# A change to a kernel

A Trainium2 kernel in raw Bass. Each change is traced through the code before it is run; then its result is given, and at the end why.

## The inputs

From the reference program:

~~~python
D_MODEL = 1024
BATCH = 1
SEQ = 256
DEPTH = 1
MIX_WIDTH = D_MODEL
RWKV_WIDTH = MIX_WIDTH // 2
POOL_WIDTH = MIX_WIDTH - RWKV_WIDTH
HEAD_SIZE = 64
N_HEADS = RWKV_WIDTH // HEAD_SIZE
D_DECAY_LORA = max(32, int(round(1.8 * RWKV_WIDTH ** 0.5 / 32)) * 32)
D_AAA_LORA = max(32, int(round(1.8 * RWKV_WIDTH ** 0.5 / 32)) * 32)
D_GATE_LORA = max(32, int(round(0.6 * RWKV_WIDTH ** 0.8 / 32)) * 32)
POOL_WINDOWS = (2, 4, 8, 16)
N_POOL_GROUPS = len(POOL_WINDOWS)
POOL_GROUP = POOL_WIDTH // N_POOL_GROUPS
D_FF = 256 * ((8 * D_MODEL // 3 + 255) // 256)
SPLIT_SIZES = (RWKV_WIDTH, RWKV_WIDTH, RWKV_WIDTH, D_DECAY_LORA, D_AAA_LORA, D_GATE_LORA, POOL_WIDTH)
RWKV_COLS = sum(SPLIT_SIZES[:6])
IN_COLS = sum(SPLIT_SIZES)
RMS_EPS = 1e-6
GN_EPS = 64e-5
L2_EPS = 1e-12
MIX_WIDTH_2 = D_MODEL
HEAD_DIM = 64
SWA_Q_HEADS = 8
SWA_KV_HEADS = 2
SWA_GROUP = SWA_Q_HEADS // SWA_KV_HEADS
WINDOW = 128
BLOCK = 128
DIFF_HEADS = 4
DIFF_VDIM = 2 * HEAD_DIM
Q_BLOCK = 128
def setup_inputs(seed=0):
    out = dict(first_inputs(seed))
    for name, value in second_inputs(seed + 1).items():
        if name != "x":
            out[name + "_2"] = value
    return out
def setup_inputs(seed=0):
    import zlib
    import numpy as np
    out = dict(_drawn_inputs(seed))
    spreads = {}
    factors = {'w_lora_up': 5.965,
     'a0': 3.165,
     'ln_b': 2.758,
     'g_mix_2': 3.094,
     'sinks_2': 8.0,
     'g_diff_2': 5.406,
     'g_cross_2': 8.0,
     'g_mem_2': 8.0,
     'g_mlp_2': 9.703,
     'g_final_2': 7.953}
    for name, (base, spread) in spreads.items():
        noise = np.random.default_rng([zlib.crc32(name.encode()), seed]).standard_normal(out[name].shape)
        drawn = base * np.exp(spread * noise) if base else spread * noise
        out[name] = __import__('jax').numpy.asarray(drawn.astype(out[name].dtype))
    for name, factor in factors.items():
        out[name] = (out[name] * factor).astype(out[name].dtype)
    return out
~~~

## The kernel

This version passes the check below. Parts that the changes do not touch are left out, as marked.

~~~python
import math
from contextlib import ExitStack
import numpy as np
import concourse.bass as bass
from concourse import mybir
F32 = mybir.dt.float32
F32R = mybir.dt.float32r
I32 = mybir.dt.int32
ALU = mybir.AluOpType
ACT = mybir.ActivationFunctionType
AX_X = mybir.AxisListType.X
P = 128
D = 1024
T = 256
NT = T // P
KC = D // P
RW = 512
NF = RW // P
FF = 2816
FC = FF // P
# ... lines 21 to 35 left out
RING = 6
LEAD = 4
B_FFN1 = 0
B_WIN = B_FFN1 + 3 * FC
N_WIN = 18
B_WOUT = B_WIN + N_WIN
# ... lines 42 to 46 left out
B_WOUT2 = B_WIN2 + N_WIN2
B_CQ = B_WOUT2 + KC
B_CO = B_CQ + KC
# ... lines 50 to 60 left out
N_VEC = _at
# ... lines 62 to 102 left out
def build(nc, t, out):
    ctx = ExitStack()
    with ctx:
        def sb(name, shape, dt=F32):
            return ctx.enter_context(nc.sbuf_tensor(name, shape, dt))
# ... lines 108 to 110 left out
        X = sb("X", [P, NT, D])
        XT = sb("XT", [P, KC, 2 * T], F32R)
        H = sb("H", [P, 3, 2 * T], F32R)
        CON = sb("CON", [P, N_CONST])
        VEC = sb("VEC", [P, P])
# ... lines 116 to 121 left out
        PS = [ctx.enter_context(nc.psum_tensor(f"ps{i}", [P, 512], F32)) for i in range(8)]
# ... lines 123 to 129 left out
        def con(name, rows=P):
            a, n = CONST_COLS[name]
            return CON[0:rows, a:a + n]
        def vec(name, i=0):
            c = VEC_ROWS[name] + i
            return VEC[:, c:c + 1]
        ident = con("ident")
        DIAG = ar(0, NT, P)
        GL, GS, SG, UL, US, HS = (ar(2048 + 768 * k, 3, T) for k in range(6))
# ... lines 139 to 144 left out
        SS, MS, RR = SMALL[:, 328:330], SMALL[:, 332:334], SMALL[:, 334:336]
        RFAC = SMALL[:, 380:382]
        RMEM = SMALL[:, 382:384]
# ... lines 148 to 177 left out
        PP = ar(EX + 2852, NF, PAD + T)
        PB = [ar(EX + 1312, NF, PAD + T), ar(1024 * 10, NF - 1, PAD + T)]
# ... lines 180 to 237 left out
        def sems(names):
            return [ctx.enter_context(nc.semaphore(n)) for n in names.split()]
        unit_used, quarter_used, hi_ready, lo_ready = \
            sems("unit_used quarter_used hi_ready lo_ready")
# ... lines 242 to 244 left out
        vec_tp, vec_ready, ss, rms, xn, tp, xt_hi = \
            sems("vec_tp vec_ready ss rms xn tp xt_hi")
        xt_ready, x_upd, rrb_mm, rrb_ready, fac_ready = \
            sems("xt_ready x_upd rrb_mm rrb_ready fac_ready")
        g_low, g_raw, g_sum, silu, u_low, u_sum, h_val, h_hi, h_ready = \
            sems("g_low g_raw g_sum silu u_low u_sum h_val h_hi h_ready")
# ... lines 251 to 264 left out
        mean_mm, gd_ready, var_mm, gn_inv, gn_mm, gn_std, bias_ready, gain_ready, y_val, y_hi, yt_ready = \
            sems("mean_mm gd_ready var_mm gn_inv gn_mm gn_std bias_ready gain_ready y_val y_hi yt_ready")
# ... lines 267 to 277 left out
        x_in = [ctx.enter_context(nc.semaphore(f"x_in{i}")) for i in range(NT)]
# ... lines 279 to 289 left out
        NTP = {"ffn1": 0, "mix": 1, "ffn2": 2, "mem": 3, "mix2": 4, "cross": 5, "mlp": 6}
        UPD = {"mix": 1, "ffn2": 2, "mix2": 4, "cross": 5, "mlp": 6}
        RRB_N = {"ffn1": 1, "mix": 2, "ffn2": 3, "mem": 4, "mix2": 5}
# ... lines 293 to 295 left out
                ("diff", 0, [0, 2, 4, 6]), ("diff", 0, [1, 3, 5, 7])]
        BLOCKS = [[(j, m, kb) for m in range(2) for kb in range(2)] for j in range(4)] + \
                 [[(j, m, 0) for m in range(4)] for j in (4, 5)] + \
                 [[(j, m, kb) for m in range(2) for kb in range(2)] for j in (6, 8)] + \
# ... lines 300 to 306 stand in the diff
        ORDER = list(range(6, 12)) + list(range(6))
        GROUPS = [6, 7, 8, 0, 1, 2, 3, 4, 5]
        BLOCK_AT = {b: (g, i) for g, bs in enumerate(BLOCKS) for i, b in enumerate(bs)}
        @block.sync
        def _(sp):
            def load(n, dn, src):
                if n >= RAW:
                    sp.wait_ge(lo_ready, n - RAW + 1 + dn)
                dst = raw[:, n % RAW, :]
                if len(src.shape) == 3:
                    dst = dst.rearrange("p (c n) -> p c n", c=src.shape[1])
                sp.dma_start(dst, src).then_inc(raw_full[n % RAW], 16)
            def cols(name, lo=None):
                v = t[name][0].rearrange("(c p) n -> p c n", p=P)
                return v[:, :, lo:lo + P] if lo is not None else v
            def rows(name):
                return t[name][0].rearrange("(j p) n -> p j n", p=P)
            sp.dma_start(CON[:, 0:N_FIRST], t["consts"][:, 0:N_FIRST]).then_inc(const_in, 16)
            sp.dma_start(FIRST, t["ffn1_norm"][0].rearrange("(a b) -> a b", b=P)).then_inc(first_in, 16)
            for tt in range(NT):
                sp.dma_start(X[:, tt, :], t["x"][0, tt * P:(tt + 1) * P, :]).then_inc(x_in[tt], 16)
            for n in range(RAW):
                load(n, 0, cols(("ffn1_w_gate", "ffn1_w_up")[n % 2], (n // 2) * P))
            def load_ffn(b, pre, first):
                g, u, d = pre + "_w_gate", pre + "_w_up", pre + "_w_down"
# ... lines 332 to 338 stand in the diff
                            if m == 0:
                                src = cols(u)[:, :, bass.ds(i * (2 * P) + (k + 1) * P, P)]
                            elif m == 1:
                                src = rows(d)[:, bass.ds(i * 2 + k, 1), :]
# ... lines 343 to 351 stand in the diff
            for i, c in enumerate((4, 5, 6, 7, 0, 1, 2, 3)):
                load(B_WOUT + i, 0, rows("w_out")[:, c:c + 1, :])
            load_ffn(B_FFN2, "ffn2", False)
            sp.wait_ge(x_upd, 4 * 2)
            sp.dma_start(GFIN, t["final_norm"].rearrange("(a n) -> a n", a=1).broadcast_to([P,
                D])).then_inc(gain_in, 16)
            sp.dma_start(MEMX, t["mem_2"][0].rearrange("(a p) n -> p a n", p=P)).then_inc(mem_in, 16)
            for i in range(N_CKV):
                load(B_CKV + i, 0, cols("w_ckv_2", i * P))
            for i in range(N_WIN2):
                load(B_WIN2 + i, 0, cols("w_in_2", i * P))
# ... lines 363 to 369 left out
            up, down = cols("w_up_2"), rows("w_down_2")
# ... lines 371 to 377 left out
            sp.wait_ge(x_upd, 4 * 5)
            sp.dma_start(GFIN, t["g_final_2"].rearrange("(a n) -> a n", a=1).broadcast_to([P,
                D])).then_inc(gain_in, 16)
            for tt in range(NT):
                sp.wait_ge(x_upd, 4 * 8 - 2 + 2 * tt)
                sp.dma_start(out[0, tt * P:(tt + 1) * P, :], X[:, tt, :]).then_inc(out_done, 16)
            sp.wait_ge(out_done, 32)
        @block.tensor
        def _(pe):
            def mm(o, st, mv, start=True, stop=True):
                return pe.matmul(o, st, mv, start=start, stop=stop, skip_group_check=True)
            def a_unit(n, dn, bank, after=None):
# ... lines 390 to 397 stand in the diff
                last.then_inc(unit_used, 1)
            def a_unit_summed(n, bank, after=None):
# ... lines 400 to 407 stand in the diff
                    last = mm(bank[:, 0:T], wlo[:, s, cs], XT[:, c, 0:T], start=False, stop=(c == KC - 1))
                last.then_inc(unit_used, 1)
            def row_scale(bank, q):
                if q == 1:
                    pe.wait_ge(warm_set, 2)
                pe.wait_ge(xn, q)
                mm(bank[:, 0:T], ONES, DIAG.rearrange("p a b -> p (a b)")).then_inc(rrb_mm, 1)
            def b_half(n, dn, act, tt, start=False, stop=False):
                pe.wait_ge(lo_ready, n + 1 + dn)
                s = n % RING
                hi = act[:, tt * P:(tt + 1) * P]
                lo = act[:, T + tt * P:T + (tt + 1) * P]
                for st, wt, a, z in ((hi, whi, start, False), (hi, wlo, False, False), (lo, whi, False, stop)):
                    for h in range(2):
                        last = mm(PS[2 * tt + h][:, :], st, wt[:, s, 512 * h:512 * h + 512], start=a, stop=z)
                if tt == NT - 1:
                    last.then_inc(unit_used, 1)
                return last
            def b_unit(n, dn, act, start=False):
                for tt in range(NT):
                    b_half(n, dn, act, tt, start)
            def b_banks(n, act, tt, quarters):
                pe.wait_ge(lo_ready, n + 1)
                s = n % RING
                hi = act[:, tt * P:(tt + 1) * P]
                lo = act[:, T + tt * P:T + (tt + 1) * P]
                for h in range(2):
                    ws = slice(512 * h, 512 * h + 512)
                    bank = PS[2 * tt + h]
                    mm(bank[:, :], hi, whi[:, s, ws], start=False, stop=False)
                    mm(bank[:, :], hi, wlo[:, s, ws], start=False, stop=False)
                    last = mm(bank[:, :], lo, whi[:, s, ws], start=False, stop=True)
                    if h < quarters:
                        last.then_inc(quarter_used, 1)
                return last
# ... lines 443 to 465 stand in the diff
                    if J + j >= 2:
                        pe.wait_ge(h_ready, J + j - 1 + dj)
                    a_unit(b + n, dn, PS[4 + j % 2], after)
                    a_unit(b + n + 1, dn, PS[6 + j % 2])
                def down(j, n, dn=0, dj=0, **k):
                    pe.wait_ge(h_ready, J + j + 1 + dj)
                    b_unit(b + n, dn, H[:, j % 2, :], **k)
                gate_up(0, 0, after=("ffn1", "ffn2")[f])
                row_scale(PS[0], RRB_N[("ffn1", "ffn2")[f]])
# ... lines 475 to 496 stand in the diff
                    pe.wait_ge(lora_act, 4)
                    if f >= 2:
                        pe.wait_ge(sa_done, f - 1)
# ... lines 500 to 506 left out
                for i in range(N_WIN):
# ... lines 508 to 512 left out
                    if i == 4:
                        pe.wait_ge(rrb_ready, RRB_N["mix"])
# ... lines 515 to 571 left out
                def tiles(p):
# ... lines 573 to 669 left out
                def fill_in():
                    nonlocal fill
                    n, tt = fill // 2, fill % 2
                    pe.wait_ge(yt_ready, max(n + 1, 2 * tt + 2))
# ... lines 674 to 744 left out
                deviations(1)
                for c in range(4):
                    pe.wait_ge(yt_ready, 4 + 1)
                    if c < 3:
# ... lines 749 to 760 stand in the diff
                    k = i - KC
                    if k >= 2:
                        pe.wait_ge(ct_ev, k - 1)
                    for tt in range(NT):
                        last = pe.transpose(PS[6 + i % 2][:, tt * P:(tt + 1) * P], CTM[:, i % 2, tt * P:(tt + 1) * P],
                                            ident)
                    last.then_inc(ct_mm, 1)
                for i in range(N_CKV):
                    if i == 2:
                        pe.wait_ge(x_upd, 4 * 3)
                    if i >= 4:
                        pe.wait_ge(c_sum, i - 3)
                    a_unit(B_CKV + i, 0, PS[Q_BANKS[i % 4]], None if i else "mem")
                    if i == 1:
                        row_scale(PS[6], RRB_N["mem"])
                    if i == 8:
                        pe.wait_ge(rrb_ready, RRB_N["mem"])
                        row_scale(PS[6], RRB_N["mix2"])
                    if i - 1 == KC:
                        pe.wait_ge(rrb_ready, RRB_N["mix2"])
                    if i - 1 >= KC:
# ... lines 782 to 788 stand in the diff
                        if i >= 4:
                            pe.wait_ge(q_sum, i - 3)
                        a_unit(B_WIN2 + i, 0, PS[Q_BANKS[i % 4]], None if i else "mix2")
                    k = i - 1
# ... lines 793 to 795 left out
                    if k == 5 or k >= 14:
                        if n_vt >= 2:
                            pe.wait_ge(vt_ev, n_vt - 1)
                        for tt in range(NT):
                            last = pe.transpose(PS[7 - 4 * (n_vt % 2)][:, tt * P:(tt + 1) * P], QKV[:, k, tt * P:(tt + 1) * P], ident)
# ... lines 801 to 877 left out
                for n in range(NT):
                    pe.wait_ge(od_norm, n + 1)
                for b in range(2):
                    for h in (2 * b, 2 * b + 1):
                        for n in range(NT):
# ... lines 883 to 896 stand in the diff
                    a_unit(B_CQ + i, 0, PS[C_BANKS[i % 4]], None if i else "cross")
                    if i == 0:
                        pe.wait_ge(x_upd, 4 * 5)
                for j in range(4):
# ... lines 901 to 909 left out
                for h in range(4):
                    pe.wait_ge(cp_ready, 3 + h // 2)
                    for kb in range(2):
                        for n in range(NT):
# ... lines 914 to 917 left out
                for h in range(4):
                    pe.wait_ge(pt_ev, 9 + h + 1)
                    for d in range(2):
                        for kb in range(2):
                            last = mm(PS[4 + h][:, d * T:(d + 1) * T], CVT[:, kb, h * 2 * P + d * P:h * 2 * P + (d + 1) * P],
# ... lines 923 to 934 stand in the diff
                        pe.wait_ge(r_ready, j - 2 + dj)
                    a_unit(B_MLP + n, dn, PS[4 + j % 3], after)
                def down(j, n, dn=0, dj=0, **k):
                    pe.wait_ge(r_ready, j + 1 + dj)
                    b_unit(B_MLP + n, dn, H[:, j % 3, :], **k)
                up(0, 0, after="mlp")
                up(1, 1)
                down(0, 2, start=True)
                up(2, 3)
                down(1, 4)
                up(3, 5)
                down(2, 6)
                with pe.Fori(0, 9) as i:
                    for k in range(3):
                        up(4 + k, 7 + 2 * k, i * 6, i * 3)
                        down(3 + k, 8 + 2 * k, i * 6, i * 3)
                up(31, 61)
                down(30, 62)
                pe.wait_ge(r_ready, FC2)
                b_last(B_MLP + 63, H[:, 31 % 3, :])
            pe.wait_ge(const_in, 16)
# ... lines 956 to 973 stand in the diff
        def _(act):
            def split_hi(n, i=None):
                c = 16 * (n // RAW + 1)
                act.wait_ge(raw_full[n % RAW], c if i is None else i * (16 * RING // RAW) + c)
                if n >= RING:
                    act.wait_ge(unit_used, n - RING + 1 if i is None else i * RING + (n - RING + 1))
                act.activation(whi[:, n % RING, :], raw[:, n % RAW, :], ACT.Copy).then_inc(hi_ready, 1)
            splits = Count()
            def split_to(n):
                while splits.n < min(n, N_UNITS):
                    split_hi(splits.n)
                    splits.next()
            def norm_sums(q, src, upd, tiles=range(NT)):
                if q and 0 in tiles:
                    act.activation(SMALL[:, 346 + q:347 + q], con("eps"), ACT.Sqrt)
                for tt in tiles:
                    if upd:
                        act.wait_ge(x_upd, 4 * (upd - 1) + 2 * tt + 2)
                    if q == 0:
                        act.wait_ge(x_in[tt], 16)
                    if q + tt:
                        act.wait_ge(ss, 2 * q + tt)
                    act.activation(SQJ, src[:, tt, :], ACT.Square, accum_out=SS[:, tt:tt + 1]).then_inc(ss, 1)
                    act.wait_ge(ss, 2 * q + tt + 1)
                    act.activation(MS[:, tt:tt + 1], SS[:, tt:tt + 1], ACT.Sqrt, scale=1.0 / D,
                                   bias=con("eps" if q in RMS_NORMS else "eps_block")).then_inc(rms, 1)
            def row_scale(dst, bank, q):
# ... lines 1001 to 1021 stand in the diff
                            split_hi(n, i)
                            if i is None:
                                splits.n = n + 1
                    if j < FC - 1:
                        next_split(0)
                    act.wait_ge(unit_used, b + n_gate + 1 + dn)
                    if J + j >= 2:
                        act.wait_ge(g_raw, J + j - 1 + dj)
                    act.activation(GL[:, q, :], PS[4 + q][:, T:2 * T], ACT.Copy).then_inc(g_low, 1)
                    if j < FC - 1:
                        next_split(1)
                    if j == 0:
                        if f == 0:
                            act.activation(SMALL[:, 356:357], con("eps"), ACT.Silu)
                        row_scale(RRB_FFN, PS[0], RRB_N[("ffn1", "ffn2")[f]])
                    act.wait_ge(unit_used, b + n_up + 1 + dn)
                    if J + j >= 2:
                        act.wait_ge(u_sum, J + j - 1 + dj)
                    act.activation(UL[:, q, :], PS[6 + q][:, T:2 * T], ACT.Copy).then_inc(u_low, 1)
                    act.wait_ge(g_sum, J + j + 1 + dj)
                    if J + j >= 2:
# ... lines 1043 to 1051 stand in the diff
                        next_split(0)
                        next_split(1)
                if f:
                    act.activation(SMALL[:, 357:358], con("eps"), ACT.Silu)
                split_to(b + LEAD)
                chunk(0)
                chunk(1)
                with act.Fori(0, 9) as i:
# ... lines 1060 to 1071 left out
            def low(i, n, bank, dst, sem_low, sem_sum, base=0):
                split_to(n + LEAD + 1)
                act.wait_ge(unit_used, n + 1)
                if base + i >= 2:
                    act.wait_ge(sem_sum, base + i - 1)
                act.activation(dst[:, i % 2, :], bank[:, T:2 * T], ACT.Copy).then_inc(sem_low, 1)
            def mix():
                def lerp(k):
# ... lines 1080 to 1083 left out
                    act.activation(WDF[:, k % 2, :], WRAW[:, k % 2, 0:T], ACT.Copy, scale=mu).then_inc(w_lerp, 1)
                def lora(f):
                    wa, gate = PS[6 - 6 * (f % 2)], PS[7 - 6 * (f % 2)]
                    act.wait_ge(lora_mm, 2 * f + 1)
                    act.activation(SW[:, f, :], wa[:, 0:T], ACT.Sigmoid, bias=vec("w0", f)).then_inc(sw_done, 1)
                    act.activation(AA[:, f, :], wa[:, T:2 * T], ACT.Sigmoid, bias=vec("a0", f)).then_inc(sa_done, 1)
                    act.wait_ge(lora_mm, 2 * f + 2)
                    act.activation(GG[:, f, :], gate[:, 0:T], ACT.Copy).then_inc(sg_done, 1)
                def key(f):
                    act.wait_ge(w_mix, 2 + f + 1)
                    act.activation(SQ[:, f, :], PK[:, f, :], ACT.Square, scale=vec("k_k", f)).then_inc(sq_ready, 1)
                    act.activation(KK[:, f, :], PK[:, f, :], ACT.Copy, scale=vec("k_k", f)).then_inc(ec_base, 1)
# ... lines 1096 to 1101 left out
                for i in range(N_WIN):
# ... lines 1103 to 1105 left out
                    if i == 2:
# ... lines 1107 to 1109 left out
                        act.activation(LW[32:64, :], LBUF[32:64, 0, :], ACT.Copy).then_inc(lora_act, 1)
# ... lines 1111 to 1117 left out
                    if i == 13:
                        act.wait_ge(cc_ready, NF)
                        act.wait_ge(ssq_mm, 1)
                        act.activation(IP[:, :, :], CC[:, :, :], ACT.Exp, scale=-LN_DECAY).then_inc(dec_done, 1)
                    if i == 14:
                        act.wait_ge(ec_ready, NF + 1)
                        act.activation(EC[:, :, :], EC[:, :, :], ACT.Exp, scale=LN_DECAY).then_inc(dec_done, 1)
                        act.activation(CC[:, :, :], CC[:, :, :], ACT.Exp, scale=LN_DECAY).then_inc(dec_done, 1)
                        act.activation(FAC, FAC, ACT.Exp, scale=LN_DECAY).then_inc(dec_done, 1)
                    if i == 15:
                        act.wait_ge(nrm_turn, 1)
                        act.activation(MXR, PS[7][0:8, 0:T], ACT.Copy).then_inc(nrm_inv, 1)
                def to_tokens(b):
                    act.wait_ge(tok_mm, b + 1)
                    dst = (VTOK[:, 0, :], VTOK[:, 1, :], BTOK, KTOK)[b]
                    act.activation(dst, PS[2 + b % 2][:, :], ACT.Copy).then_inc(tok_ev, 1)
# ... lines 1134 to 1141 left out
                def first(n):
                    f = F_ORDER[n]
                    act.wait_ge(x1_mm, n + 1)
                    act.activation(XY[:, f, 0:T], PS[2 * f][:, 0:T], ACT.Copy).then_inc(x1_ev, 1)
                def outer(n):
                    f = F_ORDER[n]
                    act.wait_ge(mm_mm, n + 1)
                    for hh in range(2):
                        act.activation(MM[:, f, hh, :, :], four(PS[2 * f + hh][:, :]), ACT.Copy).then_inc(mm_ev, 1)
                def merged(k, p):
                    act.wait_ge(xy_mm, 2 * (k - 1) + p + 1)
                    for f in PAIRS[p]:
                        if k < 5:
                            act.activation(XY[:, f, :], PS[2 * f + 1][:, :], ACT.Copy).then_inc(xy_ev, 1)
                        else:
                            act.activation(YZ[f // 2][TOP, 4 * (f % 2):4 * (f % 2) + 4, TOP],
                                           four(PS[2 * f + 1][TOP, T:2 * T]), ACT.Copy)
                            act.activation(XY[TOP, f, 0:T], PS[2 * f + 1][TOP, 0:T], ACT.Copy).then_inc(xy_ev, 1)
                def sixth(p):
                    act.wait_ge(t6_mm, p + 1)
                    act.activation(TP[BOTTOM, p::2, :], PS[4 + 2 * p][BOTTOM, :].rearrange("p (a b) -> p a b", a=2),
                                   ACT.Copy).then_inc(t6_ev, 1)
                def pooling(k):
                    act.wait_ge(pool_mm, k + 1)
                    for g in (2 * k, 2 * k + 1):
                        act.activation(XT[:, 4 + g, 0:T], PS[2 * k][:, (g % 2) * T:(g % 2 + 1) * T], ACT.Copy,
                                       scale=vec("pool_scale", g)).then_inc(pool_hi, 1)
                def rest_of(c):
                    act.wait_ge(s_r_mm, c + 1)
                    act.activation(RU[c][:, 0, :], PS[4][:, :], ACT.Copy).then_inc(s_r_ev, 1)
# ... lines 1172 to 1212 left out
                def outward(c):
                    act.wait_ge(s_y_mm, c + 1)
                    act.activation(YO[:, :, c * P:(c + 1) * P], four(PS[7][:, :]), ACT.Copy).then_inc(s_y_ev, 1)
# ... lines 1216 to 1237 left out
            def attention():
# ... lines 1239 to 1253 left out
                for i in range(N_WIN2 + 1):
# ... lines 1255 to 1260 left out
                    if k == 5 or k >= 14:
                        act.wait_ge(vt_mm, n_vt + 1)
                        for tt in range(NT):
                            ins = act.activation(VT2[:, tt, n_vt * P:(n_vt + 1) * P],
                                                 PS[7 - 4 * (n_vt % 2)][:, tt * P:(tt + 1) * P], ACT.Copy,
                                                 scale=RR[:, tt:tt + 1])
# ... lines 1267 to 1305 left out
                act.activation(ODS, ODS, ACT.Sqrt, scale=1.0 / P, bias=con("eps_block")).then_inc(od_std, 1)
# ... lines 1307 to 1311 left out
                for h in range(4):
                    act.wait_ge(odt_mm, h // 2 + 1)
                    ins = act.activation(XT[:, 4 + h, 0:T], PS[4 + h // 2][:, (h % 2) * T:(h % 2 + 1) * T], ACT.Copy,
                        scale=GD8)
# ... lines 1316 to 1319 left out
            def value(i):
                k = i - KC
                act.wait_ge(ct_mm, k + 1)
                for tt in range(NT):
                    ins = act.activation(CVT[:, tt, k * P:(k + 1) * P], PS[6 + i % 2][:, tt * P:(tt + 1) * P], ACT.Copy,
                                         scale=RMEM[:, tt:tt + 1])
                ins.then_inc(ct_ev, 1)
            def cross():
# ... lines 1328 to 1342 left out
                for h in range(4):
                    act.wait_ge(pt_mm, 9 + h + 1)
                    act.activation(CPT[:, h, :], PS[4 + h][:, :], ACT.Copy).then_inc(pt_ev, 1)
# ... lines 1346 to 1353 left out
            def mlp():
                def chunk(j, i=None):
# ... lines 1356 to 1361 left out
                    act.wait_ge(unit_used, B_MLP + max(0, 2 * j - 1) + 1 + dn)
                    if j >= 3:
                        act.wait_ge(r_sum, j - 2 + dj)
                    act.activation(UL[:, q, :], PS[4 + q][:, T:2 * T], ACT.Copy).then_inc(r_low, 1)
                    act.wait_ge(h_val, 2 * FC + j + 1 + dj)
                    if j >= 3:
                        act.wait_ge(unit_used, B_MLP + 2 * (j - 3) + 2 + 1 + dn)
                    act.activation(H[:, q, 0:T], HS[:, q, :], ACT.Copy).then_inc(r_hi, 1)
# ... lines 1370 to 1387 left out
            act.wait_ge(vec_ready, 1)
# ... lines 1389 to 1393 left out
            act.wait_ge(vec_ready, 2)
# ... lines 1395 to 1409 left out
        def _(dve):
            own = Count()
            add, sub, mul, mx, mn = ALU.add, ALU.subtract, ALU.mult, ALU.max, ALU.min
            def split_lo(n, i=None):
                dve.wait_ge(hi_ready, n + 1 if i is None else i * RING + (n + 1))
                if n >= RING:
                    dve.wait_ge(unit_used, n - RING + 1 if i is None else i * RING + (n - RING + 1))
# ... lines 1417 to 1419 left out
            def split_to(n):
                while splits.n < min(n, N_UNITS):
                    split_lo(splits.n)
                    splits.next()
            def norm_in_place(q, tiles=range(NT)):
                for tt in tiles:
# ... lines 1426 to 1428 left out
                    for h in range(2):
                        xs, hs = X[:, tt, 512 * h:512 * h + 512], slice(512 * h, 512 * h + 512)
                        dve.scalar_tensor_tensor(xs, xs, RR[:, tt:tt + 1], GFIN[:, hs], mul, mul).then_inc(x_upd, 1)
            def norm_scale(q, factor=None, nth=None, squared=False, rr=RR):
                dve.wait_ge(rms, 2 * q + 2)
                if nth:
                    dve.wait_ge(rrb_mm, nth - 1)
# ... lines 1436 to 1441 left out
                if nth:
                    for tt in range(NT):
                        ins = dve.tensor_scalar(DIAG[:, tt, :], ident, rr[:, tt:tt + 1], None, mul)
# ... lines 1445 to 1448 left out
            def rest(c, ps, scale=None):
                hi = XT[:, c, 0:T].bitcast(F32)
                if scale is None:
# ... lines 1452 to 1468 stand in the diff
                        dve.wait_ge(unit_used, end)
                    tt = k // 2
                    xs = X[:, tt, (k % 2) * 512:(k % 2 + 1) * 512]
                    if scale:
                        dve.scalar_tensor_tensor(xs, PS[k][:, :], RFAC[:, tt:tt + 1], xs, mul, add).then_inc(x_upd, 1)
                    else:
                        dve.tensor_tensor(xs, PS[k][:, :], xs, add).then_inc(x_upd, 1)
# ... lines 1476 to 1490 left out
            def position_part(part):
# ... lines 1492 to 1502 left out
                else:
# ... lines 1504 to 1513 left out
                    dve.tensor_scalar(GD8, vec("g_diff_2"), 1.0 - LAM_INIT, None, mul).then_inc(own_dve, own.next())
            def ffn(b, f):
                J = FC * f
                def chunk(j, i=None):
# ... lines 1518 to 1527 left out
                    dve.wait_ge(g_low, J + j + 1 + dj)
                    if J + j >= 2:
                        dve.wait_ge(silu, J + j - 1 + dj)
                    dve.tensor_tensor(GS[:, q, :], PS[4 + q][:, 0:T], GL[:, q, :], add).then_inc(g_raw, 1)
                    dve.wait_ge(g_raw, J + j + 1 + dj)
                    if j == 0:
                        dve.wait_ge(rrb_ready, RRB_N[("ffn1", "ffn2")[f]])
                    dve.tensor_tensor(GS[:, q, :], GS[:, q, :], RRB_FFN, mul).then_inc(g_sum, 1)
                    if j < FC - 1:
                        next_split(1)
                    dve.wait_ge(u_low, J + j + 1 + dj)
                    dve.tensor_tensor(US[:, q, :], PS[6 + q][:, 0:T], UL[:, q, :], add).then_inc(u_sum, 1)
                    dve.wait_ge(u_sum, J + j + 1 + dj)
                    dve.wait_ge(silu, J + j + 1 + dj)
# ... lines 1542 to 1552 stand in the diff
                chunk(0)
                chunk(1)
                with dve.Fori(0, 8) as i:
                    for k in range(2):
# ... lines 1557 to 1561 left out
                chunk(19)
                if f:
                    position_part(2)
                chunk(20)
# ... lines 1566 to 1574 stand in the diff
                update_x(2 * f + 1, b + 66, f + 1)
            def mix():
                CC8 = CC.rearrange("p f (c s) -> p (f c) s", c=2)
                ka, mu = VEC_ROWS["k_a"], VEC_ROWS["mu_shift"]
                dve.tensor_scalar(OMK, VEC[:, ka:ka + NF], -1.0, 1.0, mul, add).then_inc(omk_ready, 1)
                dve.tensor_scalar(OMM, VEC[:, mu:mu + 14], -1.0, 1.0, mul, add).then_inc(own_dve, own.next())
# ... lines 1581 to 1613 left out
                for i in range(N_WIN):
                    split_to(min(B_WIN + i + LEAD + 1, B_WOUT))
                    dve.wait_ge(unit_used, B_WIN + i + 1)
                    if i == 0:
                        dve.wait_ge(rrb_ready, RRB_N["mix"])
# ... lines 1619 to 1664 left out
                def window_sum(k):
                    n, first = 1 << k, k - k % 2
                    dst = PB[k % 2][:, first:, 2 * n - 1:]
                    if k == 0:
                        src = PP
                    else:
                        src = PB[1 - k % 2][:, k - (1 - k % 2):, :]
# ... lines 1672 to 1734 left out
                def pooling(k):
                    dve.wait_ge(pool_hi, 2 * k + 2)
                    for g in (2 * k, 2 * k + 1):
                        rest(4 + g, PS[2 * k][:, (g % 2) * T:(g % 2 + 1) * T], vec("pool_scale", g)).then_inc(yt_ready, 1)
# ... lines 1739 to 1793 left out
                def lower(c):
                    cs = slice(c * P, (c + 1) * P)
                    dve.wait_ge(y_hi, c + 1)
                    dve.tensor_tensor(XT[:, 0:4, T + c * P:T + (c + 1) * P], YO[:, :, cs], XT[:, 0:4, cs].bitcast(F32),
                                      sub).then_inc(yt_ready, 1)
# ... lines 1799 to 1807 left out
                split_to(B_WOUT + RING + 1)
                finish(0)
                centre(1)
                lower(0)
                split_to(B_WOUT + RING + 2)
# ... lines 1813 to 1821 stand in the diff
                for i in range(N_CKV):
                    split_to(B_CKV + i + LEAD + 1)
                    dve.wait_ge(c_low, i + 1)
                    k = i - KC
# ... lines 1826 to 1829 left out
                    if k < 0:
                        if i == 0:
                            dve.wait_ge(rrb_ready, RRB_N["mem"])
# ... lines 1833 to 1839 left out
                dve.wait_ge(rrb_ready, RRB_N["mix2"])
# ... lines 1841 to 1929 left out
                for c in range(4):
                    dve.wait_ge(o_hi, c // 2 + 1)
                    rest(c, PS[c // 2][:, (c % 2) * T:(c % 2 + 1) * T]).then_inc(yt_ready, 1)
                for h in range(4):
                    dve.wait_ge(o_hi, 2 + h // 2 + 1)
                    rest(4 + h, PS[4 + h // 2][:, (h % 2) * T:(h % 2 + 1) * T], GD8).then_inc(yt_ready, 1)
# ... lines 1936 to 1938 left out
            def cross():
# ... lines 1940 to 1970 left out
                for h in range(4):
                    dve.wait_ge(o_hi, 4 + h + 1)
                    for d in range(2):
                        rest(2 * h + d, PS[4 + h][:, d * T:(d + 1) * T]).then_inc(yt_ready, 1)
# ... lines 1975 to 1977 left out
            def mlp():
# ... lines 1979 to 2096 left out
~~~

## The check

Each version is built for the chip and then run in the instruction-level simulator with its race detector on. The run must end, and the outputs must be finite and agree with the reference within bounds. A version can fail by a data race, a semaphore race, a deadlock, NaN or inf, wrong values, a read of memory that it has not written, or a refusal by the build. The simulator fills memory that was never written with NaN and refuses most reads of bytes that still belong to an earlier tile.

## Change 1, to the kernel above

~~~diff
--- before.py
+++ after.py
@@ -300,7 +300,14 @@
                  [[(10, m, 0) for m in range(4)]]
         W_BANKS, Q_BANKS, C_BANKS = (4, 5, 2, 3), (4, 5, 0, 1), (4, 5, 6, 7)
         N_MIXED = NF + NT
-        MEM_BANKS, T_BANKS = (4, 6, 5, 7), (4, 5, 6, 7)
+        PAIR_BANKS = {"mem": (4, 6, 5, 7), "mix2": (4, 5, 6, 7)}
+        X_BANKS = ((4, 0), (5, 0), (6, 0), (7, 0), (0, 0), (1, 0), (0, T), (1, T))
+        def turned_x(name, c):
+            if name in PAIR_BANKS:
+                bank, at = PAIR_BANKS[name][c // 2], (c % 2) * T
+            else:
+                bank, at = X_BANKS[c]
+            return PS[bank][:, at:at + T]
         PAIRS = ((0, 2), (1, 3))
         F_ORDER = (0, 2, 1, 3)
         TOP, BOTTOM = slice(0, 64), slice(64, 128)
@@ -332,7 +339,7 @@
                 for n, src in ((0, cols(g, 0)), (1, cols(u, 0)), (2, cols(g, P))):
                     if not first:
                         load(b + n, 0, src)
-                with sp.Fori(0, 10) as i:
+                with sp.Fori(0, 9) as i:
                     for k in range(2):
                         for m in range(3):
                             q = 3 * k + m
@@ -343,9 +350,14 @@
                             else:
                                 src = cols(g)[:, :, bass.ds(i * (2 * P) + (k + 2) * P, P)]
                             load(b + 3 + q, i * 6, src)
-                load(b + 63, 0, cols(u, 21 * P))
-                load(b + 64, 0, rows(d)[:, 20:21, :])
-                load(b + 65, 0, rows(d)[:, 21:22, :])
+                load(b + 57, 0, cols(u, 19 * P))
+                load(b + 58, 0, rows(d)[:, 18:19, :])
+                load(b + 59, 0, cols(g, 20 * P))
+                load(b + 60, 0, cols(u, 20 * P))
+                load(b + 61, 0, cols(g, 21 * P))
+                load(b + 62, 0, cols(u, 21 * P))
+                for j in (19, 20, 21):
+                    load(b + 44 + j, 0, rows(d)[:, j:j + 1, :])
             load_ffn(B_FFN1, "ffn1", True)
             for i, c in enumerate(WIN_COLS):
                 load(B_WIN + i, 0, cols("w_in", c))
@@ -390,8 +402,8 @@
                 pe.wait_ge(lo_ready, n + 1 + dn)
                 s = n % RING
                 for c in range(KC):
-                    if after and c % 2 == 0:
-                        pe.wait_ge(xt_ready, 4 * NTP[after] + c // 2 + 1)
+                    if after:
+                        pe.wait_ge(xt_ready, KC * NTP[after] + (c - c % 2 + 2 if after in PAIR_BANKS else c + 1))
                     cs = slice(c * P, (c + 1) * P)
                     mm(bank[:, :], whi[:, s, cs], XT[:, c, :], start=(c == 0), stop=False)
                     last = mm(bank[:, 0:T], wlo[:, s, cs], XT[:, c, 0:T], start=False, stop=(c == KC - 1))
@@ -400,8 +412,8 @@
                 pe.wait_ge(lo_ready, n + 1)
                 s = n % RING
                 for c in range(KC):
-                    if after and c % 2 == 0:
-                        pe.wait_ge(xt_ready, 4 * NTP[after] + c // 2 + 1)
+                    if after:
+                        pe.wait_ge(xt_ready, KC * NTP[after] + (c - c % 2 + 2 if after in PAIR_BANKS else c + 1))
                     cs = slice(c * P, (c + 1) * P)
                     mm(bank[:, 0:T], whi[:, s, cs], XT[:, c, 0:T], start=(c == 0), stop=False)
                     mm(bank[:, 0:T], whi[:, s, cs], XT[:, c, T:2 * T], start=False, stop=False)
@@ -443,23 +455,37 @@
             def b_last(n, act):
                 b_banks(n, act, 0, 2)
                 b_banks(n, act, 1, 1).then_inc(unit_used, 1)
-            def norm_t(name, halves=range(2)):
+            def turn_x(name, tt):
+                for c in range(KC):
+                    if name == "ffn1":
+                        pe.wait_ge(x_in[tt], 16)
+                    else:
+                        pe.wait_ge(x_upd, 4 * (UPD[name] - 1) + 2 * tt + c // 4 + 1)
+                    ins = pe.transpose(turned_x(name, c)[:, tt * P:(tt + 1) * P], X[:, tt, c * P:(c + 1) * P], ident)
+                    if tt == NT - 1:
+                        ins.then_inc(tp, 1)
+            def last_two(n, acts, name):
+                b_half(n, 0, acts[0], 0)
+                b_banks(n + 1, acts[1], 0, 2)
+                b_half(n, 0, acts[0], 1)
+                if name:
+                    turn_x(name, 0)
+                b_banks(n + 1, acts[1], 1, 1).then_inc(unit_used, 1)
+                if name:
+                    turn_x(name, 1)
+            def turn_pairs(name, halves=range(2)):
                 src = MEMX if name == "mem" else X
-                banks = MEM_BANKS if name == "mem" else T_BANKS
                 for h in halves:
                     for tt in range(NT):
                         if name == "mem":
                             pe.wait_ge(mem_in, 16)
-                        elif name == "ffn1":
-                            pe.wait_ge(x_in[tt], 16)
                         else:
                             pe.wait_ge(x_upd, 4 * (UPD[name] - 1) + 2 * tt + h + 1)
-                        for b in (2 * h, 2 * h + 1):
-                            for c in (2 * b, 2 * b + 1):
-                                last = pe.transpose(PS[banks[b]][:, (c % 2) * T + tt * P:(c % 2) * T + (tt + 1) * P],
-                                                    src[:, tt, c * P:(c + 1) * P], ident)
+                        for c in range(4 * h, 4 * h + 4):
+                            ins = pe.transpose(turned_x(name, c)[:, tt * P:(tt + 1) * P], src[:, tt, c * P:(c + 1) * P],
+                                               ident)
                             if tt == NT - 1:
-                                last.then_inc(tp, 1)
+                                ins.then_inc(tp, 1)
             def ffn(b, f):
                 J = FC * f
                 def gate_up(j, n, dn=0, dj=0, after=None):
@@ -475,22 +501,33 @@
                 gate_up(1, 2)
                 pe.wait_ge(rrb_ready, RRB_N[("ffn1", "ffn2")[f]])
                 down(0, 4, start=True)
-                with pe.Fori(0, 10) as i:
+                with pe.Fori(0, 9) as i:
                     for k in range(2):
                         gate_up(2 + k, 5 + 3 * k, i * 6, i * 2)
                         down(1 + k, 7 + 3 * k, i * 6, i * 2)
-                if f == 0:
+                gate_up(20, 59)
+                gate_up(21, 61)
+                down(19, 63)
+                pe.wait_ge(h_ready, J + 21)
+                if f:
+                    turn_pairs("mem", [0])
+                b_half(b + 64, 0, H[:, 0, :], 0)
+                pe.wait_ge(h_ready, J + FC)
+                b_banks(b + 65, H[:, 2, :], 0, 2)
+                if f:
+                    turn_pairs("mem", [1])
+                else:
                     pe.wait_ge(table_in, 16 * 4)
                     pe.wait_ge(rows_in, 16 * 17)
-                    pe.wait_ge(h_ready, FC)
                     pe.transpose(PS[7][:, KC:N_VEC], ROWS[0:N_VEC - KC, :],
                                  ident[0:N_VEC - KC, 0:N_VEC - KC]).then_inc(vec_tp, 1)
-                if f:
-                    norm_t("mem", [0])
-                    pe.wait_ge(h_ready, 2 * FC)
-                    norm_t("mem", [1])
-                pe.wait_ge(h_ready, J + FC)
-                b_last(b + 65, H[:, 21 % 2, :])
+                b_half(b + 64, 0, H[:, 0, :], 1)
+                if f == 0:
+                    pe.wait_ge(vec_ready, 2)
+                    turn_x("mix", 0)
+                b_banks(b + 65, H[:, 2, :], 1, 1).then_inc(unit_used, 1)
+                if f == 0:
+                    turn_x("mix", 1)
             def mix():
                 def lora(f):
                     fs = slice(f * P, (f + 1) * P)
@@ -749,12 +786,12 @@
                         b_half(B_WOUT + 4 + c, 0, XT[:, c, :], 0)
                     else:
                         b_banks(B_WOUT + 4 + c, XT[:, c, :], 0, 2)
-                for c in range(4):
-                    pe.wait_ge(yt_ready, 4 + 2)
-                    if c < 3:
-                        b_half(B_WOUT + 4 + c, 0, XT[:, c, :], 1)
-                    else:
-                        b_banks(B_WOUT + 4 + c, XT[:, c, :], 1, 1).then_inc(unit_used, 1)
+                pe.wait_ge(yt_ready, 4 + 2)
+                for c in range(3):
+                    b_half(B_WOUT + 4 + c, 0, XT[:, c, :], 1)
+                turn_x("ffn2", 0)
+                b_banks(B_WOUT + 7, XT[:, 3, :], 1, 1).then_inc(unit_used, 1)
+                turn_x("ffn2", 1)
             def attention():
                 def turn_value(i):
                     pe.wait_ge(c_sum, i + 1)
@@ -782,7 +819,7 @@
                         turn_value(i - 1)
                 turn_value(N_CKV - 1)
                 pe.wait_ge(ct_ev, KC)
-                norm_t("mix2")
+                turn_pairs("mix2")
                 n_rope = n_vt = 0
                 for i in range(N_WIN2 + 1):
                     if i < N_WIN2:
@@ -883,14 +920,12 @@
                             last = pe.transpose(PS[4 + b][:, (h % 2) * T + n * P:(h % 2) * T + (n + 1) * P],
                                                 ODN[:, n, h * P:(h + 1) * P], ident)
                     last.then_inc(odt_mm, 1)
-                for c in range(KC):
+                for c in range(KC - 2):
                     pe.wait_ge(yt_ready, N_MIXED + max(4, c + 1))
-                    if c < KC - 1:
-                        b_unit(B_WOUT2 + c, 0, XT[:, c, :], start=(c == 0))
-                    else:
-                        b_last(B_WOUT2 + c, XT[:, c, :])
+                    b_unit(B_WOUT2 + c, 0, XT[:, c, :], start=(c == 0))
+                pe.wait_ge(yt_ready, N_MIXED + KC)
+                last_two(B_WOUT2 + KC - 2, [XT[:, c, :] for c in (KC - 2, KC - 1)], "cross")
             def cross():
-                norm_t("cross")
                 for i in range(KC):
                     if i >= 4:
                         pe.wait_ge(c_sum, N_CKV + i - 3)
@@ -923,12 +958,11 @@
                                       CPT[:, h, kb * T:(kb + 1) * T], start=(kb == 0), stop=(kb == 1))
                     last.then_inc(pv_mm, 1)
                 pe.wait_ge(sc_exp, 12 + 4)
-                for c in range(KC):
+                for c in range(KC - 2):
                     pe.wait_ge(yt_ready, N_MIXED + KC + c + 1)
-                    if c < KC - 1:
-                        b_unit(B_CO + c, 0, XT[:, c, :], start=(c == 0))
-                    else:
-                        b_last(B_CO + c, XT[:, c, :])
+                    b_unit(B_CO + c, 0, XT[:, c, :], start=(c == 0))
+                pe.wait_ge(yt_ready, N_MIXED + 2 * KC)
+                last_two(B_CO + KC - 2, [XT[:, c, :] for c in (KC - 2, KC - 1)], "mlp")
             def mlp():
                 def up(j, n, dn=0, dj=0, after=None):
                     if j >= 3:
@@ -956,18 +990,15 @@
             pe.wait_ge(first_in, 16)
             pe.transpose(PS[7][:, 0:KC], FIRST, ident[0:KC, 0:KC]).then_inc(vec_tp, 1)
             pe.wait_ge(vec_ready, 1)
-            norm_t("ffn1")
+            turn_x("ffn1", 0)
+            turn_x("ffn1", 1)
             ffn(B_FFN1, 0)
-            pe.wait_ge(vec_ready, 2)
-            norm_t("mix")
             pe.wait_ge(x_upd, 4 * 1)
             mix()
-            norm_t("ffn2")
             pe.wait_ge(x_upd, 4 * 2)
             ffn(B_FFN2, 1)
             attention()
             cross()
-            norm_t("mlp")
             pe.wait_ge(x_upd, 4 * 6)
             mlp()
         @block.scalar
@@ -1001,21 +1032,22 @@
                 act.wait_ge(rrb_mm, q)
                 act.activation(dst, bank[:, 0:T], ACT.Copy).then_inc(rrb_ready, 1)
             def norm_hi(name, gain):
-                q = NTP[name]
-                for b in range(4):
-                    act.wait_ge(tp, 4 * q + b + 1)
-                    for c in (2 * b, 2 * b + 1):
-                        bank = PS[(MEM_BANKS if name == "mem" else T_BANKS)[b]]
-                        ins = act.activation(XT[:, c, 0:T], bank[:, (c % 2) * T:(c % 2 + 1) * T], ACT.Copy,
-                            scale=vec(gain, c))
-                        if c % 2:
-                            ins.then_inc(xt_hi, 1)
+                q = KC * NTP[name]
+                for c in range(KC):
+                    if name in PAIR_BANKS:
+                        act.wait_ge(tp, q + c - c % 2 + 2)
+                    else:
+                        act.wait_ge(tp, q + (c + 1 if c < 4 else 7 + c % 2))
+                        if c >= 6:
+                            act.wait_ge(xt_ready, q + c - 1)
+                    act.activation(XT[:, c, 0:T], turned_x(name, c), ACT.Copy, scale=vec(gain, c)).then_inc(xt_hi, 1)
             def ffn(b, f):
                 J = FC * f
                 def chunk(j, i=None):
                     dj, dn = (0, 0) if i is None else (i * 2, i * 6)
                     q = j % 2
-                    n_gate, n_up = (0, 1) if j == 0 else (3 * j - 1, 3 * j)
+                    n_gate, n_up = (0, 1) if j == 0 else (61, 62) if j == 21 else (3 * j - 1, 3 * j)
+                    slot = 2 if j == 21 else q
                     def next_split(k):
                         n = b + 3 * j + 4 + k
                         if n < N_UNITS:
@@ -1043,9 +1075,9 @@
                         act.wait_ge(h_val, J + j - 1 + dj)
                     act.activation(SG[:, q, :], GS[:, q, :], ACT.Silu).then_inc(silu, 1)
                     act.wait_ge(h_val, J + j + 1 + dj)
-                    if j >= 2:
+                    if 2 <= j < 21:
                         act.wait_ge(unit_used, b + 3 * (j - 2) + 4 + 1 + dn)
-                    act.activation(H[:, q, 0:T], HS[:, q, :], ACT.Copy).then_inc(h_hi, 1)
+                    act.activation(H[:, slot, 0:T], HS[:, q, :], ACT.Copy).then_inc(h_hi, 1)
                     if j < FC - 1:
                         next_split(2)
                     else:
@@ -1452,17 +1484,14 @@
                     return dve.tensor_tensor(XT[:, c, T:2 * T], ps, hi, sub)
                 return dve.scalar_tensor_tensor(XT[:, c, T:2 * T], ps, scale, hi, mul, sub)
             def norm_lo(name, gain):
-                q = NTP[name]
-                for b in range(4):
-                    dve.wait_ge(xt_hi, 4 * q + b + 1)
-                    for c in (2 * b, 2 * b + 1):
-                        bank = PS[(MEM_BANKS if name == "mem" else T_BANKS)[b]]
-                        ins = rest(c, bank[:, (c % 2) * T:(c % 2 + 1) * T], vec(gain, c))
-                    ins.then_inc(xt_ready, 1)
-            def update_x(nth, end, scale=0):
+                q = KC * NTP[name]
+                for c in range(KC):
+                    dve.wait_ge(xt_hi, q + (c - c % 2 + 2 if name in PAIR_BANKS else c + 1))
+                    rest(c, turned_x(name, c), vec(gain, c)).then_inc(xt_ready, 1)
+            def update_x(nth, end, scale=0, tiles=range(NT)):
                 if scale:
                     dve.wait_ge(fac_ready, scale)
-                for k in range(4):
+                for k in range(2 * tiles[0], 2 * tiles[-1] + 2):
                     if k < 3:
                         dve.wait_ge(quarter_used, 3 * (nth - 1) + k + 1)
                     else:
@@ -1542,11 +1571,15 @@
                     dve.tensor_tensor(HS[:, q, :], SG[:, q, :], US[:, q, :], mul).then_inc(h_val, 1)
                     dve.wait_ge(h_val, J + j + 1 + dj)
                     dve.wait_ge(h_hi, J + j + 1 + dj)
-                    dve.tensor_tensor(H[:, q, T:2 * T], HS[:, q, :], H[:, q, 0:T].bitcast(F32),
+                    slot = 2 if j == 21 else q
+                    dve.tensor_tensor(H[:, slot, T:2 * T], HS[:, q, :], H[:, slot, 0:T].bitcast(F32),
                         sub).then_inc(h_ready, 1)
                     if j < FC - 1:
                         next_split(2)
                     else:
+                        if f == 0:
+                            dve.wait_ge(vec_tp, 2)
+                            dve.tensor_copy(VEC[:, KC:N_VEC], PS[7][:, KC:N_VEC]).then_inc(vec_ready, 1)
                         next_split(0)
                         next_split(1)
                 split_to(b + LEAD)
@@ -1566,9 +1599,6 @@
                 if f:
                     position_part(3)
                 chunk(21)
-                if f == 0:
-                    dve.wait_ge(vec_tp, 2)
-                    dve.tensor_copy(VEC[:, KC:N_VEC], PS[7][:, KC:N_VEC]).then_inc(vec_ready, 1)
                 if f:
                     split_to(B_CKV + LEAD)
                     norm_lo("mem", "g_mem_2")
@@ -1813,9 +1843,10 @@
                 invert(1)
                 finish(1)
                 lower(1)
-                for c in range(2, LEAD + 1 + KC - RING - 1):
-                    split_to(B_WOUT + RING + c + 1)
-                update_x(2, B_WOUT + KC)
+                split_to(B_WOUT + RING + 4)
+                update_x(2, B_WOUT + KC, tiles=[0])
+                split_to(B_WOUT + LEAD + KC)
+                update_x(2, B_WOUT + KC, tiles=[1])
             def attention():
                 norm_scale(3, nth=RRB_N["mem"], rr=RMEM)
                 dve.wait_ge(gain_in, 16)
~~~

### Trace

1. Hunks in order.
 - `turned_x`/`X_BANKS`: for ffn1, mix, ffn2, cross and mlp, chunks 0..3 go to banks 4..7, c4/c6 to the halves of PS[0], c5/c7 to the halves of PS[1]. mem and mix2 keep pairs.
 - sync: the ffn loop makes 9 trips, then units 57..65 are loaded explicitly.
 - `a_unit`, `a_unit_summed`: xt_ready now counts 8 per norm.
 - PE: `turn_x`, `last_two`, `turn_pairs`; tp counts 8 per norm.
 - PE ffn tail is reordered, and down 21 reads H slot 2.
 - mix, attention and cross tails put transposes inside the last two output units.
 - ACT: `norm_hi` waits, `n_gate, n_up` and `slot` for j=21.
 - DVE: `norm_lo`, `update_x(tiles=)`, `slot`, the VEC copy moved into chunk 21, and the mix tail split in two.

2. Do the loads match the PE's units? The sync loop at i=8 loads b+51..b+56 = u17, d16, g18, u18, d17, g19. Then 57 u19, 58 d18, 59 g20, 60 u20, 61 g21, 62 u21, and `b + 44 + j` gives 63, 64, 65 = d19, d20, d21. The PE loop at i=8, k=1 runs `gate_up(19)` on 56/57 and `down(18)` on 58. Then come 59/60, 61/62, 63, 64, 65. The first trip has g2/u2 at 5/6 and d1 at 7. All match.

3. Can the reordered tail deadlock on splits? Chunk j splits b+3j+4+k: chunk 18 gives 58..60, chunk 19 gives 61..63, chunk 20 gives 64..66, chunk 21 gives 67, 68. `gate_up(21, 61)` needs h_ready J+20 and lo_ready b+63. Unit 62 is split inside chunk 19 and needs unit_used b+57, already met. `down(19, 63)` needs lo_ready b+64, and split 63 needs unit_used b+58. Chunk 20's split 66 needs unit_used b+61, after that chunk's own up wait of b+61. Chunk 21 waits b+62 for the gate and b+63 for the up, matching units 61 and 62. Units 64 and 65 are already split by chunk 20, before either is needed. No cycle.

4. H slots. Chunk 20 writes slot 0 after unit_used b+59, so down 18 (unit 58) has finished. Chunk 21 writes slot 2 with no unit wait. Slot 1 still belongs to down 19, which is why the slot differs. Slot 2's earlier reader is ffn1's unit 65, long before ffn2. PE reads `H[:, 2, :]` after h_ready J+FC, and both halves are written (ACT `H[:, slot, 0:T]`, DVE `H[:, slot, T:2 * T]`). No printed line puts anything else in slot 2 during an ffn. The aliases in the omitted lines cannot be checked.

5. ffn1 tail. After h_ready 22, PE transposes ROWS into PS[7]; chunk 21's PS[7] reads are over by then. DVE increments h_ready first, then waits `vec_tp, 2`, copies, and sets vec_ready 2. PE waits vec_ready 2 before `turn_x("mix", 0)` writes bank 7. Between them PE runs only `b_half(b + 64, ..., 1)`, whose split exists. DVE's splits 67 and 68 need unit_used 62 and 63, already reached. This closes.

6. Can turning tile 0 overwrite accumulators? `turn_x("mix", 0)` waits x_upd 1 for c<4 (banks 4..7) and x_upd 2 for c≥4 (PS[0], PS[1]). Updates k=0 and k=1 read exactly PS[0] and PS[1]; at x_upd 2 both are read. Tile 1 accumulates in PS[2], PS[3] and is untouched. DVE needs quarter_used 1 and 2 for them, given by `b_banks(b + 65, ..., 0, 2)` earlier. Then `b_banks(..., 1, 1)` gives quarter 3 and the unit increment, and `turn_x(...,1)` waits x_upd 3 and 4. Banks 2 and 3 (DVE) against 4..7, 0, 1 (PE) are disjoint.

7. PE against ACT/DVE on shared banks. tp is incremented at tile 1, once per c. For c=0..3, tp q+c+1 means a complete bank that PE no longer writes. c=4 waits q+7, so c6, the other occupant of PS[0], is done; c=5 waits q+8; c=6 waits q+7 and c=7 waits q+8. PE has left the bank each time.

8. ACT against DVE. Collisions count even for two reads, says the Trainium skill on PSUM. DVE reads c after xt_hi q+c+1. ACT c=6 on PS[0] waits xt_ready q+5, so DVE's c4 read is complete. ACT c=7 on PS[1] waits q+6, so c5 is complete. ACT c=5 (PS[1]) may overlap DVE c4 (PS[0]), and ACT c=6 may overlap DVE c5: different banks. DVE's c6 and c7 follow ACT's c6 and c7 by xt_hi. For pairs, tp and xt_hi both wait for c−c%2+2, so ACT has left the bank before DVE enters. No conflict.

9. The new ACT wait on xt_ready needs DVE to reach `norm_lo` without work that ACT issues after `norm_hi`. The printed DVE code runs `norm_lo("mem")` before `norm_scale(3)`. The other call orders are left out, so no cycle can be shown.

10. First overwrite after a turn. The first unit in ffn, mem, cross and mlp goes to bank 4: unpaired c=0 waits xt_ready q+1 (bank 4 holds only c0), and paired waits q+2 (c0 and c1). By its c=7, xt_ready is q+8, so `row_scale(PS[0])` and the second unit's bank 6 follow every DVE read. The changed code keeps counts 8·NTP throughout: tp, xt_hi and xt_ready each rise eight times per name.

11. mem in ffn2. Half 0 goes to banks 4 and 6 after h_ready J+21, when chunk 20 (banks 4, 6) is finished. Chunk 21 is on 5 and 7. Half 1 goes to 5 and 7 after h_ready J+FC. The order is right. MEMX waits only on x_upd 8, and its DMA follows load 65, which needs earlier splits.

12. mix tail. DVE `split_to(B_WOUT + RING + 4)` ends at index 9, needing units through 3. Unit 7 (tile 0) needs lo_ready B_WOUT+8: present. Update k=0,1 takes quarters 4 and 5. PE turns tile 0 on x_upd 5, 6 after units 4, 5, 6 have been counted. DVE then splits 10 and 11 (units 4 and 5 used). The old loop also ended at B_WOUT+12, before any update, so ACT's hi splits cannot depend on x_upd 5. Then quarter 6, unit_used B_WOUT+8 and x_upd 7, 8. `range(2*tiles[0], 2*tiles[-1]+2)` gives 0..1, 2..3, or 0..3. No loop of waits.

13. `last_two`: unit n is counted before `turn_x(name, 0)` and only n+1 after it. A cycle would need DVE to split index 13 (relative to the output units) before its update; that line is left out, but LEAD = 4 points to 10. Both calls first wait for all of yt_ready, so banks 4..7 have been read and XT is ready. XT rewrites wait on tp of tile 1, issued after the last matmul reading XT; matmuls complete in program order, as the Trainium skill states.

14. Weighing up: every followed chain closes. The riskiest new access is the turned x in PS[0]/PS[1], closed by `pe.wait_ge(x_upd, ... + c // 4 + 1)` on the write and `act.wait_ge(xt_ready, q + c - 1)` between readers. What remains open is hidden: an alias of H slot 2, and the order of calls around `norm_hi`. The forecast is a pass.

Verdict before the run: it passes the check (chance of passing: 79 in 100).

### Result

The version passed the check. It also gave the right result on a Trainium2 chip.

## Why change 1 passed

A near version failed with a data race:

~~~text
PsumBankConflict: PSUM bank conflict (core 0): PE WRITE(ps4) and the earlier DVE READ(ps4) both use PSUM bank 4, partitions 0-31, and nothing orders them: the earlier instruction is DVE instruction #628 and engine PE is only synchronized with DVE instructions through #627.
[cut]
~~~

From that version to this one:

~~~diff
--- before.py
+++ after.py
@@ -404,5 +404,5 @@
                 for c in range(KC):
                     if after:
-                        pe.wait_ge(xt_ready, KC * NTP[after] + c + 1)
+                        pe.wait_ge(xt_ready, KC * NTP[after] + (c - c % 2 + 2 if after in PAIR_BANKS else c + 1))
                     cs = slice(c * P, (c + 1) * P)
                     mm(bank[:, :], whi[:, s, cs], XT[:, c, :], start=(c == 0), stop=False)
@@ -414,5 +414,5 @@
                 for c in range(KC):
                     if after:
-                        pe.wait_ge(xt_ready, KC * NTP[after] + c + 1)
+                        pe.wait_ge(xt_ready, KC * NTP[after] + (c - c % 2 + 2 if after in PAIR_BANKS else c + 1))
                     cs = slice(c * P, (c + 1) * P)
                     mm(bank[:, 0:T], whi[:, s, cs], XT[:, c, 0:T], start=(c == 0), stop=False)
~~~

The easiest break is at the first unit after a paired turn. For `"mem"` and `"mix2"`, `PAIR_BANKS` puts chunks 0 and 1 in the two halves of bank 4, and the first unit goes to `PS[Q_BANKS[0]]`, also bank 4. Its first matmul, with `start=(c == 0)`, writes where DVE's `rest(1, ...)` still reads. The new wait asks for `c - c % 2 + 2`, so at c=0 PE waits for `xt_ready` q+2, after both DVE reads.

The near version waited for `c + 1`. At c=0 that is q+1: chunk 0 done, chunk 1 perhaps not. The message fits: PE is synchronized through DVE #627 (likely the chunk 0 read), and #628 (likely chunk 1) still reads ps4. The message does not say which norm; `"mem"` comes first in program order, so it is likely.

Unpaired names keep `c + 1` safely, because c0 is alone in bank 4, and PS[0] and PS[1] are first rewritten after the first unit has waited for q+8.

The rule, in the Trainium skill's PSUM page and the message: two engines on one bank and quadrant must be ordered, whichever bytes they touch.

The trace in hindsight. Step 10 decided it: bank 4 holds only c0 when unpaired, c0 and c1 when paired, so q+1 and q+2 are the right counts. This is exactly what the near version broke, although step 14 ranked PS[0]/PS[1] as the riskiest.



Steps 4, 9 and 13 rested on left-out lines: aliases of H slot 2, call order around `norm_hi`, and DVE's splits before the cross and mlp updates. Step 12's claim about ACT's hi splits was an inference from the old loop. The pass settles these for the check, and the correct chip run is consistent with them.

To carry over. When a change counts a semaphore per chunk instead of per bank, check for each PSUM bank how many chunks it holds, and that the next writer of the bank waits for the last reader of all of them.
